# A change to a kernel

A Trainium2 kernel in Tile. Each change is traced through the code before it is run; then its result is given, and at the end why.

## The inputs

From the reference program:

~~~python
D_MODEL = 1024
BATCH = 1
SEQ = 256
DEPTH = 2
HGRN_HEADS = 8
HGRN_EXPAND = 128
HGRN_VDIM = 128
HGRN_KEY_WIDTH = HGRN_HEADS * HGRN_EXPAND
HGRN_VAL_WIDTH = HGRN_HEADS * HGRN_VDIM
HGRN_SCALE = HGRN_EXPAND ** -0.5
CHUNK = 64
F_MIN = 1e-6
CONV_CH = D_MODEL
CONV_K = 3
D_FF = 2816
N_EXPERTS = 8
TOP_K = 2
EPS = 1e-6
N_DENSE = (DEPTH + 1) // 2
N_MOE = DEPTH // 2
IN_SPLITS = (HGRN_KEY_WIDTH, HGRN_KEY_WIDTH, HGRN_VAL_WIDTH, HGRN_VAL_WIDTH,
             CONV_CH, CONV_CH, CONV_CH, D_MODEL, D_MODEL)
IN_WIDTH = sum(IN_SPLITS)
HEAD_DIM = 64
ROT_DIM = HEAD_DIM // 4
ROPE_THETA = 500000.0
Q_BLOCK = 128
NEG = -1e30
PLE_DIM = 256
DA_HEADS = 4
DA_QK = DA_HEADS * 2 * HEAD_DIM
DA_VDIM = 2 * HEAD_DIM
DA_WIDTH = DA_HEADS * DA_VDIM
DSA_HEADS = 8
DSA_WIDTH = DSA_HEADS * HEAD_DIM
IDX_HEADS = 8
IDX_DIM = 64
DSA_TOPK_MAX = 256
NSA_GROUPS = 2
NSA_HPG = 4
NSA_HEADS = NSA_GROUPS * NSA_HPG
NSA_WIDTH = NSA_HEADS * HEAD_DIM
KV_C = NSA_GROUPS * HEAD_DIM
CMP_LEN = 32
def setup_inputs(seed=0):
    out = dict(first_inputs(seed))
    for name, value in second_inputs(seed + 1).items():
        if name != "x":
            out[name + "_2"] = value
    return out
def setup_inputs(seed=0):
    import zlib
    import numpy as np
    out = dict(_drawn_inputs(seed))
    spreads = {}
    factors = {'lower_bounds': 4.711,
     'norm_g_2': 3.622,
     'diff_lambda_2': 3.309,
     'diff_subln_g_2': 8.0,
     'cmp_pe_k_2': 8.0,
     'cmp_pe_v_2': 4.64,
     'ple_norm_g_2': 70.36,
     'final_norm_g_2': 22.705}
    for name, (base, spread) in spreads.items():
        noise = np.random.default_rng([zlib.crc32(name.encode()), seed]).standard_normal(out[name].shape)
        drawn = base * np.exp(spread * noise) if base else spread * noise
        out[name] = __import__('jax').numpy.asarray(drawn.astype(out[name].dtype))
    for name, factor in factors.items():
        out[name] = (out[name] * factor).astype(out[name].dtype)
    return out
~~~

## The kernel

This version passes the check below. Parts that the changes do not touch are left out, as marked.

~~~python
import math
from contextlib import ExitStack
import concourse.bass as bass
import concourse.tile as tile
from concourse import mybir
from concourse._compat import with_exitstack
F32 = mybir.dt.float32
F32R = mybir.dt.float32r
BF16 = mybir.dt.bfloat16
I32 = mybir.dt.int32
U32 = mybir.dt.uint32
AF = mybir.ActivationFunctionType
OP = mybir.AluOpType
AX = mybir.AxisListType
P = 128
T = 256
D = 1024
KB = 8
HEADS = 8
FF = 2816
NE = 8
EPS = 1e-6
F_MIN = 1e-6
HSCALE = 128 ** -0.5
NEG = -1e30
class _Op:
    def __init__(self, hi, lo, per):
        self.hi, self.lo, self.per = hi, lo, per
    def _get(self, ts, kb, n):
        t, r = ts[kb // self.per], kb % self.per
        return t[:, r:r + n, :]
    def h(self, kb):
        return self._get(self.hi, kb, 1)[:, 0, :]
    def l(self, kb):
        return self._get(self.lo, kb, 1)[:, 0, :]
    def pair(self, u):
        return [self._get(t, 2 * u, 2).rearrange("p a t -> p (a t)") for t in (self.hi, self.lo)]
class _Squares:
    def __init__(self, k):
        self.k = k
        self.acc = k.act.tile([P, 2, T], F32, tag=k.sqtag, name="sqa", bufs=2)
    def add(self, u, scale=None):
        k, nc = self.k, self.k.nc
        dst = self.acc if u == 0 else k.t512().rearrange("p (a t) -> p a t", a=2)
        for j in range(1 if scale is None else 2):
            s = slice(None) if scale is None else slice(j, j + 1)
            src = k.xT[:, 2 * u:2 * u + 2, :][:, s, :]
            sc = 1.0 if scale is None else scale[:, 2 * u + j:2 * u + j + 1]
            nc.scalar.activation(dst[:, s, :], src, AF.Square, scale=sc)
        if u:
            nc.gpsimd.tensor_add(self.acc, self.acc, dst)
    def mean(self):
        k, nc = self.k, self.k.nc
        ps = k.psa()
        for i in range(2):
            for j in range(2):
                nc.tensor.matmul(ps[:, i * P:(i + 1) * P], self.acc[:, j, i * P:(i + 1) * P], k.ones,
                                 start=j == 0, stop=j == 1)
        ms = k.sml.tile([P, 2], F32, tag="ms", name="ms")
        nc.vector.tensor_scalar(ms, ps[:, 0:T].rearrange("p (i c) -> p i c", i=2)[:, :, 0], 1.0 / D, None, OP.mult)
        return ms
class _Norm:
    def __init__(self, k, col):
        self.k, self.col = k, col
        self.x = k.kop_pair()
        self.sq = _Squares(k)
    def block(self, u):
        k = self.k
        for m in (2 * u, 2 * u + 1):
            k.split(self.x.h(m), self.x.l(m), k.xT[:, m, :], self.col[:, m:m + 1])
        self.sq.add(u)
    def finish(self):
        k = self.k
        self.rt = k.rsqrt(self.sq.mean(), 2)
        self.rb = k.bcast_rows(self.rt, "rb")
        return self
class _Route:
    def __init__(self, k, col, rw):
        self.k, self.col, nc = k, col, k.nc
        self.xw = k.slot(0, name="xw")
        self.hh = k.act.tile([P, 2, D], F32R, tag="s1", name="hh")
        self.hl = k.act.tile([P, 2, D], F32R, tag="s2", name="hl")
        self.rw = k.sml.tile([P, KB, NE], F32, tag="rw", name="rw", bufs=1)
        nc.scalar.dma_start(self.rw, rw.rearrange("(kb p) e -> p kb e", p=P))
        self.lg = k.psa()
        self.sq = _Squares(k)
    def block(self, u):
        k, nc, PE = self.k, self.k.nc, self.k.nc.tensor
        for m in (2 * u, 2 * u + 1):
            nc.scalar.activation(self.xw[:, m, :], k.xT[:, m, :], AF.Copy, scale=self.col[:, m:m + 1])
            PE.matmul(self.lg[0:NE, 0:T], self.rw[:, m, :], self.xw[:, m, :], start=m == 0, stop=m == KB - 1)
        self.sq.add(u)
        ps = k.psa()
        for i in range(2):
# ... lines 95 to 99 left out
    def finish(self):
        self.rt = self.k.rsqrt(self.sq.mean(), 2)
        return self
class _Norm2:
    def __init__(self, k):
        self.k = k
        self.x = k.kop_pair()
        self.wf = k.vcol("final_norm", 0)
        self.sq = [_Squares(k), _Squares(k)]
        for u in range(4):
            for m in (2 * u, 2 * u + 1):
                k.split(self.x.h(m), self.x.l(m), k.xT[:, m, :], k.wfg[:, m:m + 1])
            self.sq[0].add(u)
            self.sq[1].add(u, self.wf)
        if k.stop == "blk1":
            self.finish()
    def finish(self):
        k, nc = self.k, self.k.nc
        V = nc.vector
        ms1, ms2 = self.sq[0].mean(), self.sq[1].mean()
        r1 = k.rsqrt(ms1, 2)
        t = k.sml.tile([P, 2], F32, tag="n2t", name="n2t")
        V.tensor_mul(t, r1, r1)
        V.tensor_mul(t, t, ms2)
        r2 = k.rsqrt(t, 2)
        self.rt = k.sml.tile([P, 2], F32, tag="n2r", name="n2r")
        V.tensor_mul(self.rt, r1, r2)
        self.rb = k.bcast_rows(self.rt, "rb")
        r1b = k.bcast_rows(r1, "rb")
        for m in range(KB):
            V.scalar_tensor_tensor(k.xT[:, m, :], k.xT[:, m, :], self.wf[:, m:m + 1], r1b, OP.mult, OP.mult)
        return self
class _Final:
    def __init__(self, k):
        self.k = k
        self.sq = _Squares(k)
        self.y = [k.act.tile([P, 4, T], F32, tag="t4", name="yf", bufs=5) for _ in range(2)]
        self.col = k.vcol("final_norm_g_2", 0)
    def block(self, u):
        k, nc = self.k, self.k.nc
        for m in (2 * u, 2 * u + 1):
            nc.vector.tensor_scalar(self.y[m // 4][:, m % 4, :], k.xT[:, m, :], self.col[:, m:m + 1], None, OP.mult)
        self.sq.add(u)
    def finish(self):
        k, nc = self.k, self.k.nc
        rt = k.rsqrt(self.sq.mean(), 2)
        for i in range(2):
            for hf in range(2):
                ps = k.psa()
                for j in range(4):
                    nc.tensor.transpose(ps[:, j * P:(j + 1) * P], self.y[hf][:, j, i * P:(i + 1) * P], k.ident)
                t = k.t512()
                k.scaled(t, ps, rt[:, i:i + 1])
                nc.sync.dma_start(k.out[0, i * P:(i + 1) * P, hf * 512:hf * 512 + 512], t)
class _Kernel:
    def __init__(self, ctx, tc, a, out):
        self.ctx, self.tc, self.nc, self.a, self.out = ctx, tc, tc.nc, a, out
        pool = lambda name, bufs, **kw: ctx.enter_context(tc.tile_pool(name=name, bufs=bufs, **kw))
        self.cst = pool("cst", 1)
        self.tmp = pool("tmp", 4)
    def pools(self, ctx, n, raw, wsp, kop, kper, pg, pa):
        self.sqtag = ("xl", "sqa")[n - 1]
        pool = lambda name, bufs, **kw: ctx.enter_context(self.tc.tile_pool(name=f"{name}{n}", bufs=bufs, **kw))
        self.kper = kper
        self.sml = pool("sml", 3)
        self.rawp = pool("rawp", raw)
        self.wsp = pool("wsp", wsp)
        self.kop = pool("kop", kop)
        self.act = pool("act", 1)
        self.pg = pool("pg", pg, space=bass.MemoryType.PSUM)
        self.pa = pool("pa", pa, space=bass.MemoryType.PSUM)
    def kop_pair(self, nkb=KB):
        per = self.kper
        mk = lambda: [self.kop.tile([P, per, T], F32R, tag="kop", name="kop") for _ in range(0, nkb, per)]
        return _Op(mk(), mk(), per)
    def psg(self):
        return self.pg.tile([P, 512], F32, tag="pg", name="pg")
    def psa(self):
        return self.pa.tile([P, 512], F32, tag="pa", name="pa")
    def t512(self):
        return self.tmp.tile([P, 512], F32, tag="t512", name="t512")
    def split(self, hi, lo, src, scale):
        nc = self.nc
        nc.scalar.activation(hi, src, AF.Copy, scale=scale)
        nc.vector.scalar_tensor_tensor(lo, src, scale, hi.bitcast(F32), OP.mult, OP.subtract)
    def split1(self, hi, lo, src):
        nc = self.nc
        nc.scalar.activation(hi, src, AF.Copy)
        nc.vector.tensor_sub(lo, src, hi.bitcast(F32))
    def load(self, src, shape):
        n = math.prod(shape)
        raw = self.rawp.tile([P, 2048], F32, tag="raw", name="raw")
        v = raw[:, :n]
        if len(shape) == 2:
            v = v.rearrange("p (a b) -> p a b", a=shape[0])
        self.nc.sync.dma_start(v, src)
        return v
    def wsplit(self, raw, shape):
        n = math.prod(shape)
        hi = self.wsp.tile([P, 1024], F32R, tag="whi", name="whi")
        lo = self.wsp.tile([P, 1024], F32R, tag="wlo", name="wlo")
        h = hi[:, :n].rearrange("p (a b) -> p a b", a=shape[0])
        l = lo[:, :n].rearrange("p (a b) -> p a b", a=shape[0])
        self.split1(h, l, raw)
        return h, l
    def mm3(self, out, ahi, alo, bhi, blo, start, stop):
        mm = self.nc.tensor.matmul
        mm(out, ahi, bhi, start=start, stop=False)
        mm(out, ahi, blo, start=False, stop=False)
        mm(out, alo, bhi, start=False, stop=stop)
    def gemm_fm(self, w, x, nkb, c0, ncols, evict):
        ucols = 2048 // nkb
        ccols = 1024 // nkb
        bank = None
        m = 0
        for u0 in range(0, ncols, ucols):
            n = min(ucols, ncols - u0)
            raw = self.load(
                w[:, c0 + u0:c0 + u0 + n].rearrange("(kb p) c -> p kb c", p=P), (nkb, n))
            for q0 in range(0, n, ccols):
                whi, wlo = self.wsplit(raw[:, :, q0:q0 + ccols], (nkb, ccols))
                for b in range(ccols // P):
                    if m % 2 == 0:
                        bank = self.psg()
                    o = bank[:, (m % 2) * T:(m % 2) * T + T]
                    for kb in range(nkb):
                        ws = slice(b * P, b * P + P)
                        self.mm3(o, whi[:, kb, ws], wlo[:, kb, ws], x.h(kb), x.l(kb),
                                 kb == 0, kb == nkb - 1)
                    if m % 2:
                        evict(m // 2, bank)
                    m += 1
    def gemm_tm(self, w, x, c0, ncols, evict):
        for u0 in range(0, ncols, 512):
            n = min(512, ncols - u0)
# ... lines 235 to 248 left out
    def bc2(self, rb):
        return rb.unsqueeze(1).to_broadcast([P, 2, T])
    def rsqrt(self, ms, n, tag="rt"):
        nc = self.nc
        e = self.sml.tile([P, n], F32, tag=tag + "e", name="rse")
        nc.vector.tensor_scalar(e, ms, EPS, None, OP.add)
        r = self.sml.tile([P, n], F32, tag=tag, name="rs")
        nc.gpsimd.tensor_tensor(r, e, self.mhalf[:, :n], OP.pow)
        return r
    def bcast_rows(self, rt, tag):
        nc = self.nc
        ps = self.psa()
        for i in range(2):
            nc.tensor.matmul(ps[:, i * P:i * P + P], rt[:, i:i + 1].to_broadcast([P, P]), self.ident,
                             start=True, stop=True)
        rb = self.sml.tile([P, T], F32, tag=tag, name="rb", bufs=2)
        nc.vector.tensor_copy(rb, ps[:, :T])
        return rb
    def setup(self):
        nc, cst, a = self.nc, self.cst, self.a
        g = nc.gpsimd
        def mk(name, shape, dt=F32):
            return cst.tile(shape, dt, tag=name, name=name)
# ... lines 272 to 276 left out
        self.upper = self.act.tile([P, P], F32, tag="upper", name="upper")
        g.affine_select(self.upper, self.ones, pattern=[[1, P]], base=0, channel_multiplier=-1,
                        compare_op=OP.is_gt, fill=0.0)
        self.xT = mk("xT", [P, KB, T])
        self.mhalf = mk("mhalf", [P, 16])
        nc.vector.memset(self.mhalf, -0.5)
        rows1 = self.act.tile([P, P], F32, tag="s1", name="rows1")
# ... lines 284 to 297 left out
        rows2 = self.act.tile([P, P], F32, tag="s2", name="rows2")
# ... lines 299 to 303 left out
        for i, nm in enumerate(("cmp_pe_k_2", "cmp_pe_v_2")):
# ... lines 305 to 307 left out
        ps = self.psa()
# ... lines 309 to 313 left out
        w = self.sml.tile([P, 8], F32, tag="lbm", name="lbm", bufs=1)
        e0 = self.sml.tile([P, 8], F32, tag="lbe0", name="lbe0", bufs=1)
        e1 = self.sml.tile([P, 8], F32, tag="lbe1", name="lbe1", bufs=1)
# ... lines 317 to 332 left out
        xt = self.act.tile([P, 2, D], F32, tag="s0", name="xtok")
# ... lines 334 to 336 left out
        mk1 = lambda name, shape: self.act.tile(shape, F32, tag=name, name=name)
# ... lines 338 to 359 left out
        self.lm["d"] = m
    def vcol(self, name, layer, n=8):
        r = self.col[name] + layer * n
        return self.v1[:, r:r + n]
    def load_x(self, nxt):
        nc = self.nc
        for u in range(4):
            ps = self.psa()
            for j in range(2):
                for i in range(2):
                    nc.tensor.transpose(ps[:, (j * 2 + i) * P:(j * 2 + i + 1) * P],
                                        self.x0[:, i, (2 * u + j) * P:(2 * u + j + 1) * P], self.ident)
            nc.scalar.copy(self.xT[:, 2 * u:2 * u + 2, :].rearrange("p a t -> p (a t)"), ps)
            nxt.block(u)
    def add_x(self, u, ps, nxt):
        xs = self.xT[:, 2 * u:2 * u + 2, :].rearrange("p a t -> p (a t)")
        self.nc.vector.tensor_add(xs, xs, ps)
        nxt.block(u)
    def slot(self, i, shape=(P, KB, T), name=None):
        return self.act.tile(list(shape), F32, tag=f"s{i}", name=name or f"s{i}")
    def mixer(self, layer, nrm, nxt):
        nc, a = self.nc, self.a
        V, A = nc.vector, nc.scalar
# ... lines 383 to 388 left out
        rv = self.sml.tile([P, 2], F32, tag="rv", name="rv")
        V.tensor_scalar(rv, nrm.rt, 0.5 * HSCALE, None, OP.mult)
        rh = self.sml.tile([P, 2], F32, tag="rh", name="rh")
        V.tensor_scalar(rh, nrm.rt, 0.5, None, OP.mult)
        rsq = self.sml.tile([P, T], F32, tag="rsq", name="rsq", bufs=1)
        V.tensor_mul(rsq, nrm.rb, nrm.rb)
        lf, kk, cum, q = (self.slot(i) for i in range(4))
        def ev_f(u, ps):
            V.tensor_tensor(pr(lf, u), f3(ps), rb2, OP.mult)
            A.activation(pr(kk, u), pr(lf, u), AF.Sigmoid, scale=-1.0)
            A.activation(pr(lf, u), pr(lf, u), AF.Sigmoid)
            if layer:
                for h in (2 * u, 2 * u + 1):
                    V.tensor_scalar(lf[:, h, :], lf[:, h, :], self.omlb[:, h:h + 1], self.lb[:, h:h + 1],
                                    OP.mult, OP.add)
                    V.tensor_scalar(kk[:, h, :], kk[:, h, :], self.omlb[:, h:h + 1], None, OP.mult)
            V.tensor_scalar(pr(lf, u), pr(lf, u), F_MIN, None, OP.max)
# ... lines 406 to 410 left out
        def ev_q(u, ps):
            V.tensor_tensor(pr(q, u), f3(ps), rb2, OP.mult)
            t = self.t512()
            A.activation(t, pr(q, u).rearrange("p a t -> p (a t)"), AF.Tanh, scale=0.5)
            V.scalar_tensor_tensor(pr(q, u), f3(t), 1.0, pr(q, u), OP.add, OP.mult)
# ... lines 416 to 418 left out
        def ev_v(c, n, i, ps):
            A.activation(v[:, i, c:c + n], ps, AF.Copy, scale=rv[:, i:i + 1])
        def ev_g(c, n, i, ps):
            t = self.t512()
            A.activation(t, ps, AF.Tanh, scale=rh[:, i:i + 1])
            V.tensor_scalar(g[:, i, c:c + n], ps, nrm.rt[:, i:i + 1], None, OP.mult)
            V.scalar_tensor_tensor(g[:, i, c:c + n], t, 1.0, g[:, i, c:c + n], OP.add, OP.mult)
# ... lines 426 to 429 left out
        vt = self.act.tile([P, KB, T + 2], F32, tag="s5", name="vt")
        V.memset(vt[:, :, 0:2], 0.0)
        cc = self.kop_pair()
        def ev_b(u, ps):
            V.tensor_tensor(vt[:, 2 * u:2 * u + 2, 2:], f3(ps), self.bc2(rsq), OP.mult)
        def ev_u(u, ps):
            s = vt[:, 2 * u:2 * u + 2, 2:]
            V.tensor_tensor(s, f3(ps), s, OP.mult)
# ... lines 438 to 450 left out
        def ev_gate(t):
            def ev(u, ps):
                V.tensor_tensor(pr(t, u), f3(ps), rb2, OP.mult)
                A.activation(pr(t, u), pr(t, u), AF.Tanh, scale=0.5)
            return ev
        def ev_yb(u, ps):
            V.scalar_tensor_tensor(pr(tb, u), pr(tb, u), 1.0, f3(ps), OP.add, OP.mult)
# ... lines 458 to 470 left out
        def ev_ya(u, ps):
            t = pr(ta, u)
            V.scalar_tensor_tensor(t, t, 1.0, f3(ps), OP.add, OP.mult)
            V.tensor_add(t, t, pr(tb, u))
            self.split(*mg.pair(u), t.rearrange("p a t -> p (a t)"), 0.5)
# ... lines 476 to 479 left out
    def hgrn(self, grp, layer, lf, kk, cum, q, v, g, o):
        nc = self.nc
        V, A, PE = nc.vector, nc.scalar, nc.tensor
        hs = slice(2 * grp, 2 * grp + 2)
        tl = lambda nm, bufs=1: self.act.tile([P, 512], F32, tag=nm, name=nm, bufs=bufs)
# ... lines 485 to 499 left out
        et = self.sml.tile([P, 2, 4], F32, tag="het", name="het")
        A.activation(et.rearrange("p h c -> p (h c)").unsqueeze(2), tot, AF.Exp)
        fq = self.sml.tile([P, 2, 2, 2], F32, tag="hfq", name="hfq")
# ... lines 503 to 505 left out
        kx = self.act.tile([P, 2, 2, 64], F32, tag="kx", name="kx")
        qx = self.act.tile([P, 2, 2, 64], F32, tag="qx", name="qx")
        V.tensor_tensor(kx, hc(ke)[:, :, 0:2, :], fq[:, :, 0, :].unsqueeze(3).to_broadcast([P, 2, 2, 64]), OP.mult)
        V.tensor_tensor(qx, hc(qe)[:, :, 2:4, :], fq[:, :, 1, :].unsqueeze(3).to_broadcast([P, 2, 2, 64]), OP.mult)
        s = self.act.tile([P, 4, P], F32, tag="hs", name="hs")
        b4 = lambda t: t.rearrange("p (a t) -> p a t", a=4)
        def level(h, l, r):
            ps = self.psa()
            for i in range(4):
                PE.matmul(ps[:, i * P:i * P + P], b4(l)[:, i, :], b4(r)[:, i, :], start=True, stop=True)
            mk = self.lm[h].unsqueeze(1).to_broadcast([P, 4, P])
            if h == 32:
                V.tensor_tensor(s, b4(ps), mk, OP.mult)
            else:
                V.copy_predicated(s, mk.bitcast(U32), b4(ps))
# ... lines 521 to 540 left out
        ps = self.psa()
# ... lines 542 to 544 left out
        s2 = self.act.tile([P, 2, P], F32, tag="hs2", name="hs2")
        ps = self.psa()
# ... lines 547 to 556 left out
        sq = self.t512()
        A.activation(sq, po, AF.Square)
        ss = self.sml.tile([P, 4], F32, tag="hss", name="hss")
# ... lines 560 to 572 left out
    def dense(self, j, nrm, nxt):
        nc, a = self.nc, self.a
        V, A = nc.vector, nc.scalar
        nrm.finish()
        rb2 = self.bc2(nrm.rb)
        rhb = self.sml.tile([P, T], F32, tag="rsq", name="rhb", bufs=1)
# ... lines 579 to 581 left out
        ghi = [self.act.tile([P, KB, T], F32R, tag=f"s{i}", name=f"ghi{i}") for i in range(3)]
        glo = [self.act.tile([P, KB, T], F32R, tag=f"s{i + 3}", name=f"glo{i}") for i in range(3)]
# ... lines 584 to 598 left out
        w2 = a["dense_w2"][j]
# ... lines 600 to 615 left out
    def moe(self, j, nrm):
        nc, a = self.nc, self.a
        V, A, PE = nc.vector, nc.scalar, nc.tensor
        sm = lambda shape, tag, dt=F32: self.sml.tile(shape, dt, tag=tag, name=tag, bufs=1)
        lt = sm([NE, T], "lt")
        V.tensor_copy(lt, nrm.lg[0:NE, 0:T])
        ps = self.psa()
# ... lines 623 to 628 left out
        iot = self.act.tile([P, 2, P], F32, tag="kx", name="iot")
        nc.gpsimd.iota(iot, pattern=[[P, 2], [1, P]], base=0, channel_multiplier=0, allow_small_or_imprecise_dtypes=True)
        sel = sm([P, 2, NE], "sel")
# ... lines 632 to 638 left out
        V.tensor_copy(ix, i8[:, :, 0:2])
        V.tensor_tensor(oh2, iota8.unsqueeze(1).unsqueeze(1).to_broadcast([P, 2, 2, NE]),
                        ix.unsqueeze(3).to_broadcast([P, 2, 2, NE]), OP.is_equal)
        V.tensor_add(sel, oh2[:, :, 0, :], oh2[:, :, 1, :])
        ps = self.psa()
        s16 = [sel[:, i, :].unsqueeze(1).to_broadcast([P, 16, NE]) for i in range(2)]
        p3 = ps.rearrange("p (b n e) -> p b n e", b=4, e=NE)
        PE.matmul(p3[:, 0], self.upper, s16[0], start=True, stop=True)
# ... lines 647 to 649 left out
        PE.matmul(p3[:, 2], self.ones, s16[1], start=False, stop=True)
        pos = sm([P, 2, NE], "pos")
        V.tensor_copy(pos, p3[:, 0:2, 0, :])
        cmx = sm([P, 1], "cmx")
        V.tensor_reduce(cmx, p3[:, 2, 0, :], AX.X, OP.max)
        over = sm([P, 1], "over", I32)
        V.tensor_scalar(over, cmx, float(P), None, OP.is_gt)
        nrm.finish()
        tw = sm([P, 2, 2], "tw")
        V.tensor_sub(tw[:, :, 1], m8[:, :, 1], m8[:, :, 0])
        V.tensor_mul(tw[:, :, 1], tw[:, :, 1], nrm.rt)
        A.activation(tw[:, :, 1], tw[:, :, 1], AF.Exp)
        V.tensor_scalar(tw[:, :, 0], tw[:, :, 1], 1.0, None, OP.add)
        V.reciprocal(tw[:, :, 0], tw[:, :, 0])
        V.tensor_mul(tw[:, :, 1], tw[:, :, 1], tw[:, :, 0])
        gr = sm([P, 2, NE, 2], "gr")
        gt = sm([P, 2, NE], "gt")
        w8 = lambda n: tw[:, :, n:n + 1].to_broadcast([P, 2, NE])
        V.tensor_tensor(gr[:, :, :, 0], oh2[:, :, 0, :], w8(0), OP.mult)
        V.tensor_tensor(gt, oh2[:, :, 1, :], w8(1), OP.mult)
        V.tensor_add(gr[:, :, :, 0], gr[:, :, :, 0], gt)
        V.tensor_copy(gr[:, :, :, 1], nrm.rt.unsqueeze(2).to_broadcast([P, 2, NE]))
        def run(base):
            self.experts(j, nrm, iot[:, base, :], pos, sel, gr)
        run(0)
        cond = nc.values_load(over[0:1, 0:1], min_val=0, max_val=1)
        with self.tc.If(cond > 0):
            run(1)
    def experts(self, j, nrm, iot, pos, sel, gr):
        nc, a = self.nc, self.a
        V, A, PE = nc.vector, nc.scalar, nc.tensor
        hh, hl = nrm.hh, nrm.hl
        oh = self.act.tile([P, 2, NE, P], F32R, tag="s3", name="oh")
        oht = self.act.tile([P, NE, T], F32R, tag="s4", name="oht")
        gs = self.sml.tile([P, NE, 4], F32, tag="gs", name="gs", bufs=1)
        def places(pr):
            for e in (2 * pr, 2 * pr + 1):
                for i in range(2):
                    V.tensor_scalar(oh[:, i, e, :], iot, pos[:, i, e:e + 1], sel[:, i, e:e + 1],
                                    OP.is_equal, OP.mult)
        def rows(pr):
# ... lines 691 to 697 left out
            for n in range(2):
                e = 2 * pr + n
                for i in range(2):
                    PE.matmul(ps[:, n * P:(n + 1) * P].rearrange("p (c r) -> p c r", r=2), oh[:, i, e, :].bitcast(F32),
                              gr[:, i, e:e + 1, :].to_broadcast([P, 64, 2]), start=i == 0, stop=i == 1)
            g = gs[:, 2 * pr:2 * pr + 2, :]
            V.tensor_copy(g[:, :, 0:2], ps[:, 0:2 * P].rearrange("p (n c) -> p n c", n=2)[:, :, 0:2])
# ... lines 705 to 721 left out
        def scatter(pr):
            yhi, ylo = yv(ys_[pr].hi[0]), yv(ys_[pr].lo[0])
            for u in range(4):
                ps = self.psa()
                for m in range(2):
                    o = ps[:, m * T:(m + 1) * T]
                    ds = slice((2 * u + m) * P, (2 * u + m + 1) * P)
                    for q in range(2):
                        PE.matmul(o, yhi[:, q, ds], oht[:, 2 * pr + q, :], start=q == 0, stop=False)
                        PE.matmul(o, ylo[:, q, ds], oht[:, 2 * pr + q, :], start=False, stop=q == 1)
                xs = self.xT[:, 2 * u:2 * u + 2, :].rearrange("p a t -> p (a t)")
                V.tensor_add(xs, xs, ps)
        def up(e, f0, n):
            x = xs_[e // 2]
            es = slice(e % 2 * P, e % 2 * P + P)
            ab = []
            uk = 2048 // n
            for w in (a["expert_w1"][j, e], a["expert_w3"][j, e]):
                bank = self.psg()
                for k0 in range(0, KB, uk):
                    raw = self.load(w[k0 * P:(k0 + uk) * P, f0:f0 + n].rearrange("(kb p) c -> p kb c", p=P), (uk, n))
                    for c0 in range(0, uk, uk // 2):
                        whi, wlo = self.wsplit(raw[:, c0:c0 + uk // 2, :], (uk // 2, n))
                        for c in range(uk // 2):
                            kb = k0 + c0 + c
                            self.mm3(bank[:, :n], x.h(kb)[:, es], x.l(kb)[:, es], whi[:, c, :], wlo[:, c, :],
                                     kb == 0, kb == KB - 1)
                ab.append(bank[:, :n])
            t = self.t512()[:, :n]
            A.activation(t, ab[0], AF.Tanh, scale=gs[:, e, 3:4])
            V.scalar_tensor_tensor(t, t, 1.0, ab[0], OP.add, OP.mult)
            V.scalar_tensor_tensor(t, t, gs[:, e, 2:3], ab[1], OP.mult, OP.mult)
            return t
        def down(e, f0, n, par, t):
            if f0 == 0:
                acc_[e] = [self.psa(), self.psa()]
            acc = acc_[e]
# ... lines 759 to 761 left out
            ghi = self.act.tile([P, 512], F32R, tag=("qe", "ke")[par], name="ghi")
            glo = self.act.tile([P, 512], F32R, tag=("dq", "dk")[par], name="glo")
            self.split1(ghi[:, :n], glo[:, :n], ps[:, :n])
            w2 = a["expert_w2"][j, e]
            for k0 in range(0, n // P, 2):
                r0 = f0 + k0 * P
                raw = self.load(w2[r0:r0 + 2 * P, :].rearrange("(kb p) c -> p kb c", p=P), (2, D))
                for c in range(2):
                    whi, wlo = self.wsplit(raw[:, c:c + 1, :], (1, D))
                    ks = slice((k0 + c) * P, (k0 + c + 1) * P)
                    first = f0 == 0 and k0 + c == 0
                    last = f0 + (k0 + c + 1) * P == FF
                    for h in range(2):
                        cs = slice(h * 512, h * 512 + 512)
                        self.mm3(acc[h], ghi[:, ks], glo[:, ks], whi[:, 0, cs], wlo[:, 0, cs], first, last)
            if f0 + n < FF:
                return
            if e % 2 == 0:
# ... lines 780 to 800 left out
    def dump(self):
        nc = self.nc
        for i in range(2):
            for hf in range(2):
                ps = self.psa()
                for j in range(4):
                    nc.tensor.transpose(ps[:, j * P:j * P + P], self.xT[:, hf * 4 + j, i * P:i * P + P], self.ident)
                t = self.t512()
                nc.vector.tensor_copy(t, ps)
                nc.sync.dma_start(self.out[0, i * P:i * P + P, hf * 512:hf * 512 + 512], t)
    def setup2(self):
        nc, cst, a, sml = self.nc, self.cst, self.a, self.sml
        V, A, g = nc.vector, nc.scalar, nc.gpsimd
        def mk(name, shape, dt=F32):
            return cst.tile(shape, dt, tag=name, name=name)
        def tp(name, shape, dt=F32):
            return sml.tile(shape, dt, tag="c2" + name, name=name, bufs=1)
        self.identb = mk("identb", [P, P], BF16)
        V.tensor_copy(self.identb, self.ident)
        tri = self.tmp.tile([P, P], F32, tag="t512", name="tri")
# ... lines 821 to 865 left out
        dl = self.tmp.tile([P, 2, 4, 64], F32, tag="t512", name="dl")
        nc.scalar.dma_start(dl.rearrange("p l c d -> p (l c d)"),
                            a["diff_lambda_2"].rearrange("l c d -> (l c d)").partition_broadcast(P))
        pr = self.tmp.tile([P, 2, 2, 64], F32, tag="t512", name="pr")
# ... lines 870 to 882 left out
        self.wfg = mk("wfg", [P, KB])
        V.tensor_mul(self.wfg, self.vcol("final_norm", 0), self.vcol("norm_g_2", 0))
    def rope(self, z, c0, nh):
        V = self.nc.vector
# ... lines 887 to 902 left out
    def turn(self, z, cols, dst):
        nc = self.nc
        for b0 in range(0, len(cols), 2):
            blk = cols[b0:b0 + 2]
            ps = self.psa()
            for j, c in enumerate(blk):
                for i in range(2):
                    n = j * 2 + i
                    nc.tensor.transpose(ps[:, n * P:(n + 1) * P], z[:, i, c:c + P], self.ident)
            d = dst[:, b0:b0 + len(blk), :].rearrange("p a t -> p (a t)")
            self.evict(d, ps[:, :len(blk) * T])
    def twice(self, z, cols):
        zd = self.act.tile([P, 2, 512], F32, tag="t4", name="zd", bufs=5)
        for n, c in enumerate(cols):
            d = zd[:, :, n * P:(n + 1) * P].rearrange("p i (a d) -> p i a d", a=2)
            self.nc.vector.tensor_copy(d, z[:, :, c:c + 64].unsqueeze(2).to_broadcast([P, 2, 2, 64]))
        return zd
# ... lines 920 to 933 left out
    def evict(self, dst, ps):
        self.flip ^= 1
        if self.flip:
            self.nc.scalar.copy(dst, ps)
        else:
            self.nc.vector.tensor_copy(dst, ps)
    def scaled(self, dst, ps, scale):
        self.flip ^= 1
        if self.flip:
            self.nc.scalar.activation(dst, ps, AF.Copy, scale=scale)
        else:
            self.nc.vector.tensor_scalar(dst, ps, scale, None, OP.mult)
    def scores(self, q, k, bias):
        nc = self.nc
        V, A, PE = nc.vector, nc.scalar, nc.tensor
        ps = self.psa()
# ... lines 950 to 960 left out
        m = self.sml.tile([P, 2], F32, tag="amax", name="amax")
# ... lines 962 to 964 left out
        p = self.act.tile([P, 3 * P], F32, tag="p", name="p", bufs=4)
        sm = self.sml.tile([P, 2], F32, tag="asum", name="asum", bufs=6)
# ... lines 967 to 969 left out
    def av(self, p, v, o0, o1):
        PE = self.nc.tensor
        ps = self.psa()
        for i in range(3):
            PE.transpose(ps[:, i * P:(i + 1) * P], p[:, i * P:(i + 1) * P], self.ident)
        pt = self.act.tile([P, 3 * P], F32, tag="pt", name="pt", bufs=2)
        self.evict(pt, ps[:, :3 * P])
        PE.matmul(o0, pt[:, 0:P], v(0), start=True, stop=True)
        PE.matmul(o1, pt[:, P:2 * P], v(0), start=True, stop=False)
        PE.matmul(o1, pt[:, 2 * P:], v(1), start=False, stop=True)
    def heads4(self, qt, q, k, bias, v):
        o = [self.psa(), self.psa()]
        rs = self.sml.tile([P, 2, 4], F32, tag="brs", name="brs")
        for n in range(4):
            h = 4 * q + n
            p, s = self.scores(qt[:, h // 2, :], k(h), bias)
            self.nc.vector.reciprocal(rs[:, :, n], s)
            hs = slice(n * P, (n + 1) * P)
            self.av(p, v, o[0][:, hs], o[1][:, hs])
        return o, rs
    def silu2(self, z):
        for i in range(2):
            t = self.t512()
            self.nc.scalar.activation(t, z[:, i, :], AF.Tanh, scale=0.5)
            self.nc.vector.scalar_tensor_tensor(z[:, i, :], t, 1.0, z[:, i, :], OP.add, OP.mult)
    def branch(self, og, scale):
        op = self.kop_pair(4)
        for u in range(2):
            ps = self.psa()
            for j in range(2):
                for i in range(2):
                    n = j * 2 + i
                    c = (2 * u + j) * P
                    self.nc.tensor.transpose(ps[:, n * P:(n + 1) * P], og[:, i, c:c + P], self.ident)
            self.split(*op.pair(u), ps, scale)
        return op
    def layer2(self, l, nrm, nxt):
        nc, a = self.nc, self.a
        V, A, PE = nc.vector, nc.scalar, nc.tensor
        act, sml = self.act, self.sml
# ... lines 1010 to 1015 left out
        b4 = h4 = lambda t: t.rearrange("p (h d) -> p h d", h=4)
        def to(tile_, c0):
            def ev(c, n, i, ps):
                self.scaled(tile_[:, i, c0 + c:c0 + c + n], ps, rt[:, i:i + 1])
            return ev
        def parts(*ps_):
            def ev(c, n, i, ps):
                for f, wd, t, c0 in ps_:
                    lo, hi = max(f, c), min(f + wd, c + n)
                    if lo < hi:
                        self.scaled(t[:, i, c0 + lo - f:c0 + hi - f], ps[:, lo - c:hi - c], rt[:, i:i + 1])
            return ev
        kv = act.tile([P, 2, 2, T], F32, tag="t4", name="kvt", bufs=5)
        zkv = act.tile([P, 2, 256], F32, tag="vc", name="zkv")
# ... lines 1030 to 1041 left out
        for s, nm in enumerate(("k", "v")):
            w1 = self.load(a[f"cmp_w1_{nm}_2"][l].rearrange("(lp p) d f -> (p d) lp f", p=2), (16, P))
            pe = self.v2[:, 20 + 32 * s + 16 * l:36 + 32 * s + 16 * l]
            kx = act.tile([P, 16, 30], F32, tag="kx", name="kx")
# ... lines 1046 to 1054 left out
            u = sml.tile([30, P], F32, tag="hu", name="hu", bufs=2)
# ... lines 1056 to 1062 left out
            hd = sml.tile([P, 2, 16], F32, tag="hd" + nm, name="hd", bufs=1)
# ... lines 1064 to 1066 left out
        w2k = sml.tile([P, 2, 64], F32, tag="w2k", name="w2k", bufs=1)
        w2v = sml.tile([P, 64], F32, tag="w2v", name="w2v", bufs=1)
# ... lines 1069 to 1071 left out
        ps = self.psa()
        PE.matmul(ps[:, 0:32], w2k.rearrange("p a d -> p (a d)"), hid[0].rearrange("p g n -> p (g n)"),
                  start=True, stop=True)
        kcb = act.tile([P, 640], F32, tag="kcb", name="kcb")
# ... lines 1076 to 1080 left out
        ps = self.psa()
        hv = sml.tile([P, 2, 4, 16], F32, tag="hv", name="hv", bufs=1)
        V.tensor_copy(hv, hid[1].unsqueeze(2).to_broadcast([P, 2, 4, 16]))
        PE.matmul(ps[:, 0:64], hv.rearrange("p g h n -> p (g h n)"), w2v, start=True, stop=True)
        vcb = act.tile([P, 8, 64], F32, tag="vcb", name="vcb")
        V.tensor_tensor(vcb, ps[:, 0:64].unsqueeze(1).to_broadcast([P, 8, 64]),
                        self.hblk.unsqueeze(2).to_broadcast([P, 8, 64]), OP.mult)
        zq = act.tile([P, 2, 1152], F32, tag="zq", name="zq")
        va = act.tile([P, 2, 512], F32, tag="va", name="va")
        ga = act.tile([P, 2, 512], F32, tag="zg", name="ga", bufs=2)
# ... lines 1091 to 1094 left out
        qt = act.tile([P, 4, T], F32, tag="t4", name="qt", bufs=5)
        self.turn(zq, [0, 128, 256, 384], qt)
        kz = [act.tile([P, 2, 2, T], F32, tag="t4", name="kz", bufs=5) for _ in range(2)]
# ... lines 1098 to 1100 left out
        for h in range(4):
# ... lines 1102 to 1105 left out
            r0 = sml.tile([P, 2], F32, tag="ar0", name="ar0")
            r1 = sml.tile([P, 2], F32, tag="ar1", name="ar1")
# ... lines 1108 to 1116 left out
        for i in range(2):
            sq = self.t512()
            A.activation(sq, oa[i], AF.Square)
            ss = sml.tile([P, 4], F32, tag="hss", name="ass")
# ... lines 1121 to 1126 left out
        zq = act.tile([P, 2, 1152], F32, tag="zq", name="zqb")
        vb = act.tile([P, 2, P], F32, tag="vb", name="vb")
        nc.gpsimd.memset(vb[:, :, 64:P], 0.0)
        gb = act.tile([P, 2, 512], F32, tag="zg", name="gb", bufs=2)
        iw = act.tile([P, 2, 8], F32, tag="iw", name="iw")
# ... lines 1132 to 1136 left out
        qt = act.tile([P, 4, T], F32, tag="t4", name="bqt", bufs=5)
        it = act.tile([P, 4, T], F32, tag="t4", name="iqt", bufs=5)
        kt = act.tile([P, 2, 2, T], F32, tag="t4", name="bkt", bufs=5)
# ... lines 1140 to 1143 left out
        sc = act.tile([P, 3 * P], F32, tag="sc", name="sc")
# ... lines 1145 to 1159 left out
        for i, s in ih:
            for _ in range(8):
                m8 = sml.tile([P, 8], F32, tag="top8", name="top8")
                V.max(m8, sc[:, s])
                V.match_replace(sc[:, s], m8, sc[:, s], -3e38)
        sb = act.tile([P, 3 * P], BF16, tag="sb", name="sb")
# ... lines 1166 to 1176 left out
        zq = act.tile([P, 2, 1152], F32, tag="zq", name="zqc")
        vc = act.tile([P, 2, 256], F32, tag="vc", name="vc")
        gc = act.tile([P, 2, 512], F32, tag="zg", name="gc", bufs=2)
        gg = act.tile([P, 2, 24], F32, tag="gg", name="gg")
# ... lines 1181 to 1183 left out
        qc = act.tile([P, 4, T], F32, tag="t4", name="qct", bufs=5)
# ... lines 1185 to 1187 left out
        qt = act.tile([P, 4, T], F32, tag="t4", name="cqt", bufs=5)
        self.turn(zq, [0, 128, 256, 384], qt)
        ks = act.tile([P, 2, 2, T], F32, tag="t4", name="kst", bufs=5)
        kw = act.tile([P, 2, 2, T], F32, tag="t4", name="kwt", bufs=5)
# ... lines 1192 to 1197 left out
        og = act.tile([P, 2, 512], F32, tag="va", name="ogc")
        for i in range(2):
# ... lines 1200 to 1203 left out
            t = sml.tile([P, 8, 16], F32, tag="cs", name="cs", bufs=2)
# ... lines 1205 to 1208 left out
            m = sml.tile([P, 8], F32, tag="cmax", name="cmax")
# ... lines 1210 to 1218 left out
            pt = sml.tile([P, P], F32, tag="cpt", name="cpt", bufs=2)
# ... lines 1220 to 1237 left out
        mgt = act.tile([P, 3, KB, T], F32, tag="mg", name="mgt")
        def ev_m(u, ps):
            n, q = u // 4, u % 4
            t = mgt[:, n, 2 * q:2 * q + 2, :]
            V.tensor_tensor(t, f3(ps), rb2, OP.mult)
            A.activation(t, t, AF.Tanh, scale=0.5)
        self.gemm_fm(w, x, KB, 5600, 3 * D, ev_m)
        mo = []
        def ev_up(n):
            def ev(u, ps):
                t = mgt[:, n, 2 * u:2 * u + 2, :]
                V.scalar_tensor_tensor(t, t, 1.0, f3(ps), OP.add, OP.mult)
                if n:
                    o = mgt[:, 0, 2 * u:2 * u + 2, :]
                    V.tensor_add(o, o, t)
                if n == 2:
                    self.split(*mo[0].pair(u), o.rearrange("p a t -> p (a t)"), 0.5)
            return ev
        for n, b in enumerate((bra, brb, brc)):
            if n == 2:
                mo.append(self.kop_pair())
            self.gemm_fm(a["w_up_2"][l, n], b, 4, 0, D, ev_up(n))
        n2 = _Norm(self, self.vcol("ple_norm_g_2", l))
        self.gemm_fm(a["w_out_2"][l], mo[0], KB, 0, D, lambda u, ps: self.add_x(u, ps, n2))
        if self.stop == f"att{l}":
            return n2
        pt = act.tile([P, 2, 256], F32, tag="va", name="ptok")
        for i in range(2):
            nc.scalar.dma_start(pt[:, i, :], a["p_2"][l, 0, i * P:(i + 1) * P, :])
        ps = self.psa()
# ... lines 1268 to 1274 left out
        gt = act.tile([P, KB, T], F32, tag="zq", name="gt")
        rb2n = self.bc2(n2.rb)
        def ev_g(u, ps):
            t = gt[:, 2 * u:2 * u + 2, :]
            V.tensor_tensor(t, f3(ps), rb2n, OP.mult)
            A.activation(t, t, AF.Tanh, scale=0.5)
        self.gemm_fm(a["w_ple_gate_2"][l], n2.x, KB, 0, D, ev_g)
        nx = nxt()
        def ev_p(u, ps):
            t = gt[:, 2 * u:2 * u + 2, :]
            V.scalar_tensor_tensor(t, t, 1.0, f3(ps), OP.add, OP.mult)
            xs = self.xT[:, 2 * u:2 * u + 2, :]
            V.scalar_tensor_tensor(xs, t, 0.5, xs, OP.mult, OP.add)
            nx.block(u)
        self.gemm_fm(a["w_ple_2"][l], po, 2, 0, D, ev_p)
        return nx
    def run(self, stop=None):
        self.stop = stop
        self.flip = 0
        V = self.vcol
        with ExitStack() as c1:
            self.pools(c1, 1, raw=4, wsp=4, kop=6, kper=8, pg=4, pa=4)
            self.setup()
            n = _Norm(self, V("norm_mix", 0))
            self.load_x(n)
            self.setup2()
            n = self.mixer(0, n, lambda: _Norm(self, V("norm_ffn", 0)))
            if stop == "mix0":
                return self.dump()
            n = self.dense(0, n, lambda: _Norm(self, V("norm_mix", 1)))
            if stop == "ffn0":
                return self.dump()
            n = self.mixer(1, n, lambda: _Route(self, V("norm_ffn", 1), self.a["router_w"][0]))
            if stop == "mix1":
                return self.dump()
            self.moe(0, n)
            if stop == "ffn1":
                return self.dump()
        with ExitStack() as c2:
            self.pools(c2, 2, raw=3, wsp=3, kop=10, kper=4, pg=3, pa=5)
            n = _Norm2(self)
            if stop == "blk1":
                return self.dump()
            n = self.layer2(0, n, lambda: _Norm(self, V("norm_g_2", 1)))
            if stop in ("att0", "ple0"):
                return self.dump()
            n = self.layer2(1, n, lambda: _Final(self))
            if stop in ("att1", "ple1"):
                return self.dump()
            n.finish()
@with_exitstack
def tile_kernel(ctx: ExitStack, tc: tile.TileContext, a, out, stop=None):
    _Kernel(ctx, tc, a, out).run(stop)
_INS = [
    "x", "w_in", "lower_bounds", "hgrn_norm_w", "conv_w", "w_proj_hgrn", "w_proj_conv", "w_out", "norm_mix",
    "norm_ffn", "dense_w1", "dense_w3", "dense_w2", "router_w", "expert_w1", "expert_w3", "expert_w2",
    "final_norm", "p_2", "positions_2", "norm_g_2", "w_in_2", "diff_lambda_2", "diff_subln_g_2", "cmp_pe_k_2",
    "cmp_w1_k_2", "cmp_w2_k_2", "cmp_pe_v_2", "cmp_w1_v_2", "cmp_w2_v_2", "w_up_2", "w_out_2", "ple_norm_g_2",
    "w_ple_2", "w_ple_gate_2", "final_norm_g_2",
]
def kernel(**inputs):
# ... lines 1336 to 1340 left out
    for name in _INS:
        v = np.ascontiguousarray(inputs[name])
        arrays[f"in_{name}_dram"] = v
        args[name] = nc.dram_tensor(f"in_{name}_dram", v.shape, mybir.dt.from_np(v.dtype), kind="ExternalInput").ap()
    out = nc.dram_tensor("out_0_dram", (1, T, D), F32, kind="ExternalOutput").ap()
# ... lines 1346 to 1350 left out
~~~

## The check

Each version is built for the chip and then run in the instruction-level simulator with its race detector on. The run must end, and the outputs must be finite and agree with the reference within bounds. A version can fail by a data race, a semaphore race, a deadlock, NaN or inf, wrong values, a read of memory that it has not written, or a refusal by the build. The simulator fills memory that was never written with NaN and refuses most reads of bytes that still belong to an earlier tile. Tile gives a tile its slot at its first write; tiles of one tag take their slots in the order in which the code first writes them, while other ready work may be reordered; a deadlock over slots is found when the kernel is built.

## Change 1, to the kernel above

~~~diff
--- before.py
+++ after.py
@@ -102,25 +102,37 @@
         return self
 class _Norm2:
     def __init__(self, k):
-        self.k = k
+        self.k, nc = k, k.nc
+        V, PE = nc.vector, nc.tensor
+        self.wf = k.vcol("final_norm", 0)
         self.x = k.kop_pair()
-        self.wf = k.vcol("final_norm", 0)
-        self.sq = [_Squares(k), _Squares(k)]
+        for m in range(KB):
+            k.split(self.x.h(m), self.x.l(m), k.xT[:, m, :], k.wfg[:, m:m + 1])
+        w2 = k.sml.tile([P, KB, 2], F32, tag="n2w", name="n2w", bufs=1)
+        V.memset(w2, 1.0)
+        V.tensor_mul(w2[:, :, 1], self.wf, self.wf)
+        ps = k.psa()
         for u in range(4):
-            for m in (2 * u, 2 * u + 1):
-                k.split(self.x.h(m), self.x.l(m), k.xT[:, m, :], k.wfg[:, m:m + 1])
-            self.sq[0].add(u)
-            self.sq[1].add(u, self.wf)
+            sq = k.t512()
+            nc.scalar.activation(sq, k.xT[:, 2 * u:2 * u + 2, :].rearrange("p a t -> p (a t)"), AF.Square)
+            for m in range(2):
+                for i in range(2):
+                    n = 2 * m + i
+                    PE.matmul(ps[:, i * P:(i + 1) * P].rearrange("p (c r) -> p c r", r=2), sq[:, n * P:(n + 1) * P],
+                              w2[:, 2 * u + m:2 * u + m + 1, :].to_broadcast([P, 64, 2]),
+                              start=u == m == 0, stop=u == 3 and m == 1)
+        ms = k.sml.tile([P, 2, 2], F32, tag="n2ms", name="n2ms", bufs=1)
+        V.tensor_scalar(ms, ps[:, 0:T].rearrange("p (i c) -> p i c", i=2)[:, :, 0:2], 1.0 / D, None, OP.mult)
+        self.ms = [ms[:, :, n] for n in range(2)]
         if k.stop == "blk1":
             self.finish()
     def finish(self):
         k, nc = self.k, self.k.nc
         V = nc.vector
-        ms1, ms2 = self.sq[0].mean(), self.sq[1].mean()
-        r1 = k.rsqrt(ms1, 2)
+        r1 = k.rsqrt(self.ms[0], 2)
         t = k.sml.tile([P, 2], F32, tag="n2t", name="n2t")
         V.tensor_mul(t, r1, r1)
-        V.tensor_mul(t, t, ms2)
+        V.tensor_mul(t, t, self.ms[1])
         r2 = k.rsqrt(t, 2)
         self.rt = k.sml.tile([P, 2], F32, tag="n2r", name="n2r")
         V.tensor_mul(self.rt, r1, r2)
@@ -157,13 +169,13 @@
         pool = lambda name, bufs, **kw: ctx.enter_context(tc.tile_pool(name=name, bufs=bufs, **kw))
         self.cst = pool("cst", 1)
         self.tmp = pool("tmp", 4)
-    def pools(self, ctx, n, raw, wsp, kop, kper, pg, pa):
+        self.rawp = [pool("rawp", 3)]
+        self.wsp = [pool("wsp", 3)]
+    def pools(self, ctx, n, kop, kper, pg, pa):
         self.sqtag = ("xl", "sqa")[n - 1]
         pool = lambda name, bufs, **kw: ctx.enter_context(self.tc.tile_pool(name=f"{name}{n}", bufs=bufs, **kw))
         self.kper = kper
         self.sml = pool("sml", 3)
-        self.rawp = pool("rawp", raw)
-        self.wsp = pool("wsp", wsp)
         self.kop = pool("kop", kop)
         self.act = pool("act", 1)
         self.pg = pool("pg", pg, space=bass.MemoryType.PSUM)
@@ -188,7 +200,8 @@
         nc.vector.tensor_sub(lo, src, hi.bitcast(F32))
     def load(self, src, shape):
         n = math.prod(shape)
-        raw = self.rawp.tile([P, 2048], F32, tag="raw", name="raw")
+        self.nraw += 1
+        raw = self.rawp[self.nraw % 4 == 0 and self.xbuf].tile([P, 2048], F32, tag="raw", name="raw")
         v = raw[:, :n]
         if len(shape) == 2:
             v = v.rearrange("p (a b) -> p a b", a=shape[0])
@@ -196,8 +209,10 @@
         return v
     def wsplit(self, raw, shape):
         n = math.prod(shape)
-        hi = self.wsp.tile([P, 1024], F32R, tag="whi", name="whi")
-        lo = self.wsp.tile([P, 1024], F32R, tag="wlo", name="wlo")
+        self.nwsp += 1
+        pool = self.wsp[self.nwsp % 4 == 0 and self.xbuf]
+        hi = pool.tile([P, 1024], F32R, tag="whi", name="whi")
+        lo = pool.tile([P, 1024], F32R, tag="wlo", name="wlo")
         h = hi[:, :n].rearrange("p (a b) -> p a b", a=shape[0])
         l = lo[:, :n].rearrange("p (a b) -> p a b", a=shape[0])
         self.split1(h, l, raw)
@@ -669,13 +684,28 @@
         V.tensor_tensor(gt, oh2[:, :, 1, :], w8(1), OP.mult)
         V.tensor_add(gr[:, :, :, 0], gr[:, :, :, 0], gt)
         V.tensor_copy(gr[:, :, :, 1], nrm.rt.unsqueeze(2).to_broadcast([P, 2, NE]))
-        def run(base):
-            self.experts(j, nrm, iot[:, base, :], pos, sel, gr)
-        run(0)
         cond = nc.values_load(over[0:1, 0:1], min_val=0, max_val=1)
+        pre = self.expert_loads(j)
+        self.xbuf = 0
         with self.tc.If(cond > 0):
-            run(1)
-    def experts(self, j, nrm, iot, pos, sel, gr):
+            self.experts(j, nrm, iot[:, 1, :], pos, sel, gr, {})
+        self.xbuf = 1
+        self.nraw, self.nwsp = 4, 2
+        self.experts(j, nrm, iot[:, 0, :], pos, sel, gr, pre)
+    def expert_loads(self, j):
+        pre = {}
+        self.nraw = self.nwsp = 0
+        for w in range(2):
+            for k0 in (0, 4):
+                pre[w, k0] = self.up_unit(j, 0, w, 0, 512, k0)
+        raw = pre[0, 0]
+        pre[0, 0] = [self.wsplit(raw[:, c:c + 2, :], (2, 512)) for c in (0, 2)]
+        return pre
+    def up_unit(self, j, e, w, f0, n, k0):
+        src = self.a[("expert_w1", "expert_w3")[w]][j, e]
+        uk = 2048 // n
+        return self.load(src[k0 * P:(k0 + uk) * P, f0:f0 + n].rearrange("(kb p) c -> p kb c", p=P), (uk, n))
+    def experts(self, j, nrm, iot, pos, sel, gr, pre):
         nc, a = self.nc, self.a
         V, A, PE = nc.vector, nc.scalar, nc.tensor
         hh, hl = nrm.hh, nrm.hl
@@ -736,12 +766,15 @@
             es = slice(e % 2 * P, e % 2 * P + P)
             ab = []
             uk = 2048 // n
-            for w in (a["expert_w1"][j, e], a["expert_w3"][j, e]):
+            for w in range(2):
                 bank = self.psg()
                 for k0 in range(0, KB, uk):
-                    raw = self.load(w[k0 * P:(k0 + uk) * P, f0:f0 + n].rearrange("(kb p) c -> p kb c", p=P), (uk, n))
+                    raw = (e == f0 == 0 and pre.get((w, k0))) or self.up_unit(j, e, w, f0, n, k0)
                     for c0 in range(0, uk, uk // 2):
-                        whi, wlo = self.wsplit(raw[:, c0:c0 + uk // 2, :], (uk // 2, n))
+                        if isinstance(raw, list):
+                            whi, wlo = raw[c0 // 2]
+                        else:
+                            whi, wlo = self.wsplit(raw[:, c0:c0 + uk // 2, :], (uk // 2, n))
                         for c in range(uk // 2):
                             kb = k0 + c0 + c
                             self.mm3(bank[:, :n], x.h(kb)[:, es], x.l(kb)[:, es], whi[:, c, :], wlo[:, c, :],
@@ -1290,10 +1323,13 @@
         return nx
     def run(self, stop=None):
         self.stop = stop
-        self.flip = 0
+        self.flip = self.nraw = self.nwsp = 0
         V = self.vcol
         with ExitStack() as c1:
-            self.pools(c1, 1, raw=4, wsp=4, kop=6, kper=8, pg=4, pa=4)
+            self.pools(c1, 1, kop=6, kper=8, pg=4, pa=4)
+            for ps, nm in ((self.rawp, "rawx"), (self.wsp, "wspx")):
+                ps.append(c1.enter_context(self.tc.tile_pool(name=nm, bufs=1)))
+            self.xbuf = 1
             self.setup()
             n = _Norm(self, V("norm_mix", 0))
             self.load_x(n)
@@ -1311,7 +1347,8 @@
             if stop == "ffn1":
                 return self.dump()
         with ExitStack() as c2:
-            self.pools(c2, 2, raw=3, wsp=3, kop=10, kper=4, pg=3, pa=5)
+            self.xbuf = 0
+            self.pools(c2, 2, kop=10, kper=4, pg=3, pa=5)
             n = _Norm2(self)
             if stop == "blk1":
                 return self.dump()
~~~

### Trace

1. Diff order.
   - `_Norm2.__init__`: the two `_Squares` go. New are `w2` [P,8,2] (sml tag n2w), one `psa` bank, four t512 `sq` tiles, 16 matmuls and `ms` [P,2,2] (tag n2ms).
   - `_Norm2.finish`: reads `self.ms[0]` and `self.ms[1]`.
   - `__init__`/`pools`: `rawp` and `wsp` become lists, 3 bufs each for the whole kernel.
   - `load`, `wsplit`: counters pick pool 0 or the extra pool 1 (tags raw, whi, wlo).
   - `moe`: preload, then the overflow pass inside `If`, then the base pass.
   - `expert_loads`, `up_unit`, `up`: preloaded units of expert 0.
   - `run`: extra pools rawx/wspx of one buf in phase 1; `xbuf` 0 in phase 2.

2. Shapes in `_Norm2`. `xT[:, 2u:2u+2, :]` flattens to 512 columns, m*256 + i*128 + t. With `n = 2 * m + i`, `sq[:, n*P:(n+1)*P]` holds feature block 2u+m and token block i. As the stationary operand it is [128 features, 128 tokens]. The moving operand is `w2[:, 2u+m:2u+m+1, :]` broadcast to 64x2, so the output is [tokens, 128] with even columns summing x² and odd columns x²·wf². This is the form that `experts` uses with `gr`. `w2` is filled with 1.0 and then column 1 gets wf², both on VectorE, ordered by Tile's dependency tracking. The operands are fp32 in SBUF and the output is PSUM, 512 bytes per group: legal.

3. Are the accumulation flags right? Both groups, i=0 at columns 0:128 and i=1 at columns 128:256, lie in the same tile `ps`, which is one 2 KiB bank, and cover all four quadrants. The loop order is u, m, i, with `start=u == m == 0`. The first trips are:
   - u=0,m=0,i=0: start True. It clears the bank's bits, writes block 0 into 0:128 and sets those bits.
   - u=0,m=0,i=1: start True. It again clears the bits of the whole bank, then writes 128:256 and sets only those bits.
   - u=0,m=1,i=0: start False. What does it find in 0:128?

   The Trainium skill's PSUM page states that a `first_mm` matmul clears written-bits over the whole 2 KiB bank across the quadrants written, not only over its own columns. It also states that a later matmul without the flag overwrites where the bit is clear. So this trip overwrites block 0's sum in columns 0:128 with block 1's.

4. The remaining trips.
   - u=0,m=1,i=1: bits of 128:256 are set, so it adds.
   - Middle, u=2,m=0: bits are set in both halves, and both add.
   - Last, u=3,m=1: both add, stop True.

   Final contents: i=1 has blocks 0..7, while i=0 has blocks 1..7. Tokens 0..127 lack the squares of features 0..127 in both `ms[0]` and `ms[1]`.

   Could issue order rescue it? The tensor engine page gives matmuls program order. Even if the scheduler swapped the two independent start matmuls, the other half would lose its block. If it ran all of group i=0 before i=1's start, the sum would survive, but nothing printed forces that. The code issues i=1's start second, and both write one tile, whose accesses on one engine stay in queue order.

5. How did the old code differ? `_Squares.mean` loops i outside and j inside, so group i=0 was complete before i=1's start cleared the bits; clearing bits leaves its data. In `gemm_fm` the first half of a bank closes before the second opens, and in `down` `acc[0]` and `acc[1]` are separate banks. The interleaving is new here.

6. Size of the effect. `ms` for tokens 0..127 is short by about one eighth of the sum if features carry similar weight. `r1` is then about 7 percent too large. `V.scalar_tensor_tensor(k.xT..., r1b, ...)` scales the residual stream by `r1`. `rt = r1 * r2` with `r2` from r1²·ms2 leaves about rsqrt(ms2), also too large by several percent. `rt` scales the `layer2` inputs, where sigmoid-like gates, a top-k selection and attention follow. The final norm removes a common scale on the stream, but not the misscaled mixture of residual and branches. Values remain finite: the mean square is still positive and EPS is added. With hi/lo split matmuls throughout, bounds looser than this would be surprising, though the bounds are not printed.

7. Could the build fail earlier, over slots? `expert_loads` sets both counters to 0. Loads 1, 2, 3 go to the main pool and load 4 to rawx. Splits 1 and 2 take main whi/wlo slots, and both read raw (0,0), whose slot then frees. Held across the `If`: two main raw slots, rawx, and two of three main whi/wlo pairs. Inside the `If`, `xbuf` is 0, so the index is False or 0, hence main, with one raw slot and one pair free. `up` and `down` load one raw, split it, multiply and go on; one slot suffices, serially. No printed line there holds two raw tiles at once. The `gather` and `rows` bodies are partly left out and cannot be examined.

8. After the `If`: nraw=4, nwsp=2, xbuf=1. In `up`, w=0,k0=0 uses the list with `raw[c0 // 2]`, c0 = 0, 2, giving entries 0 and 1. k0=4 splits with nwsp 3 (main) and 4 (wspx). w=1,k0=0 takes nwsp 5 in main, whose earliest pair has been consumed. Later loads start at nraw 5. First writes follow slot use, with no cycle.

9. Is `pre.get` in an `or` safe? An access pattern's truth value is not printed; a false one would merely load again. `{}` yields None, so `up_unit` runs. The preload assumes f0=0 with n=512; the driving loop is left out.

10. Running the overflow pass first: both passes add into `xT` and read `hh`, `hl`, `pos`, `sel` and `gr`, all written earlier. `over` is written before `values_load`. Addition order alone changes.

11. Space: phase 1 keeps 3+1 raw and 3+1 split buffers, and phase 2 keeps 3 and 3. `n2w` and `n2ms` add 80 bytes per partition before padding; the rest is unchanged. Pools nest correctly, with rawx/wspx entered last in `c1`.

12. Weighing: the pool and preload work holds as far as printed. The second `start` in the bank shared by two open groups discards block 0 for tokens 0..127. This is not a race by itself: the skill says such a kernel gets wrong numbers and no error on the chip. The forecast is finite outputs that disagree with the reference.

Verdict before the run: it gives wrong values (chance of passing: 4 in 100).

### Result

The version deadlocked.

~~~text
DeadlockException: Deadlock detected!
Tile raw_16513 (needed by I-16514, InstDMACopy from kernel.py::208) is waiting for a slot of tag 'raw' (without tag= or offset=, a tile's tag is its name) of pool 'rawx' (bufs=1); all of that tag's slots are held by raw_9110.
Tile whi_16431 (needed by I-16433, InstActivation from kernel.py::199) is waiting for a slot of tag 'whi' (without tag= or offset=, a tile's tag is its name) of pool 'wspx' (bufs=1); all of that tag's slots are held by whi_16390.
Tile raw_9189 (needed by I-9120, BassTileConditionalBlock from kernel.py::690) is waiting for a slot of tag 'raw' (without tag= or offset=, a tile's tag is its name) of pool 'rawp' (bufs=3); only 2 of that tag's slots are held (by raw_9106, raw_9108), but this control-flow block can't start until as many are free as its body uses.
If the tiles on a line above must be live at the same time, raise bufs= for their tag or give some of them another tag.
  line 1383, in kernel: with tile.TileContext(nc) as tc:
~~~

## Trying a fix

The block I-9120 needs more than one free slot of `rawp`, but raw_9106 and raw_9108, units (0, 4) and (1, 0) of `expert_loads`, hold two of three until the base pass after the `If`. raw_9110, unit (1, 4), holds `rawx` for the same reason; whi_16390, a base-pass split, took `wspx` ahead of the block. Their readers wait on base-pass tiles ordered behind the body's. Step 7 counted one live raw, not the block's reservation. Preload and body share `rawp` and `wsp`: that set it off. The two need separate pools; one-slot `rawx` and `wspx` for the body keep all four preloads, and order later users behind it. Hidden second fault, found in step 3: interleaved starts in one bank lose a sum; give each `i` its bank.

~~~diff
--- before.py
+++ after.py
@@ -112,5 +112,5 @@
         V.memset(w2, 1.0)
         V.tensor_mul(w2[:, :, 1], self.wf, self.wf)
-        ps = k.psa()
+        ps = [k.psa(), k.psa()]
         for u in range(4):
             sq = k.t512()
@@ -119,9 +119,10 @@
                 for i in range(2):
                     n = 2 * m + i
-                    PE.matmul(ps[:, i * P:(i + 1) * P].rearrange("p (c r) -> p c r", r=2), sq[:, n * P:(n + 1) * P],
+                    PE.matmul(ps[i][:, 0:P].rearrange("p (c r) -> p c r", r=2), sq[:, n * P:(n + 1) * P],
                               w2[:, 2 * u + m:2 * u + m + 1, :].to_broadcast([P, 64, 2]),
                               start=u == m == 0, stop=u == 3 and m == 1)
         ms = k.sml.tile([P, 2, 2], F32, tag="n2ms", name="n2ms", bufs=1)
-        V.tensor_scalar(ms, ps[:, 0:T].rearrange("p (i c) -> p i c", i=2)[:, :, 0:2], 1.0 / D, None, OP.mult)
+        for i in range(2):
+            V.tensor_scalar(ms[:, i, :], ps[i][:, 0:2], 1.0 / D, None, OP.mult)
         self.ms = [ms[:, :, n] for n in range(2)]
         if k.stop == "blk1":
@@ -202,5 +203,6 @@
         n = math.prod(shape)
         self.nraw += 1
-        raw = self.rawp[self.nraw % 4 == 0 and self.xbuf].tile([P, 2048], F32, tag="raw", name="raw")
+        pool = self.rawp[self.xbuf == 2 or self.nraw % 4 == 0 and self.xbuf]
+        raw = pool.tile([P, 2048], F32, tag="raw", name="raw")
         v = raw[:, :n]
         if len(shape) == 2:
@@ -211,5 +213,5 @@
         n = math.prod(shape)
         self.nwsp += 1
-        pool = self.wsp[self.nwsp % 4 == 0 and self.xbuf]
+        pool = self.wsp[self.xbuf == 2 or self.nwsp % 4 == 0 and self.xbuf]
         hi = pool.tile([P, 1024], F32R, tag="whi", name="whi")
         lo = pool.tile([P, 1024], F32R, tag="wlo", name="wlo")
@@ -686,6 +688,7 @@
         V.tensor_copy(gr[:, :, :, 1], nrm.rt.unsqueeze(2).to_broadcast([P, 2, NE]))
         cond = nc.values_load(over[0:1, 0:1], min_val=0, max_val=1)
+        self.xbuf = 0
         pre = self.expert_loads(j)
-        self.xbuf = 0
+        self.xbuf = 2
         with self.tc.If(cond > 0):
             self.experts(j, nrm, iot[:, 1, :], pos, sel, gr, {})
@@ -698,7 +701,6 @@
         for w in range(2):
             for k0 in (0, 4):
-                pre[w, k0] = self.up_unit(j, 0, w, 0, 512, k0)
-        raw = pre[0, 0]
-        pre[0, 0] = [self.wsplit(raw[:, c:c + 2, :], (2, 512)) for c in (0, 2)]
+                raw = self.up_unit(j, 0, w, 0, 512, k0)
+                pre[w, k0] = raw if w or k0 else [self.wsplit(raw[:, c:c + 2, :], (2, 512)) for c in (0, 2)]
         return pre
     def up_unit(self, j, e, w, f0, n, k0):
~~~

The preload fills only main slots, and the block asks only for the one raw slot and one split pair of the extra pools, which nothing before it keeps. Splitting unit (0, 0) first frees the slot for the fourth load. The body must run with one slot of each; the printed `up` and `down` allow it. Separate banks cure the lost sums and take two of five `pa` slots. Left-out expert lines and other tags reserved by the block remain the risk. Chance of passing: 80 in 100.

The patched version passed the check.

The run bears out that separating the preload's pools from the body's removes the deadlock; the patched version was not run on a chip. The patch cures the fault for the check. It gives up slots: the overflow pass has one `raw` slot and one `whi`/`wlo` pair, and the fourth preload waits for the splits of unit (0, 0). Preloading only into `rawx` and `wspx` might be another mend, with fewer preloads; it was not tried. No run tested the two banks alone.

## Why change 1 failed

The rule that decides the case is in the build's message: a control-flow block cannot start until as many slots of a tag are free as its body uses. Tiles of one tag are also first written in code order, so a reader after the block that needs such a slot queues behind the body.

Before the change nothing was loaded ahead of the `If` for use after it: `run(0)` came first and read its own loads, so the block found the slots free or about to be freed.

On a chip. The build stops while the instructions are being ordered, so no program exists and nothing reaches a chip.

The trace in hindsight. Step 7 went wrong. It counted the held tiles correctly, two main raw slots and `rawx`, then wrote "one slot suffices, serially". That treats the block's body as if its loads took slots of a three-slot pool one at a time, while the block waits for all that it uses. The printed order already warned of trouble: the holders' readers stand after the block, and the block shares their pool.

Step 8's "with no cycle" is also false: `nwsp` 3 draws on the main `wsp`, whose tags the block's tiles claim first. Step 12's verdict that the pool work holds falls with these, and so does its forecast of finite, wrong outputs: the build stopped, so there were no outputs.

The fault of steps 3 and 4 still stands by the PSUM page: the second `start` in one bank clears the first group's bits. It was not run, because the build stopped first. The patched version lacks it, with `ps = [k.psa(), k.psa()]`.

To carry over. When tiles loaded before a Tile `If` are read only after it, check that they leave free, in each tag they hold, as many slots as the block's body uses, or, failing that, that their later readers need nothing queued behind the block; count the block's slots as needed at its start, not one at a time.
